# A change to a kernel

A Trainium2 kernel in Tile. Each change is traced through the code before it is run; then its result is given, and at the end why.

## The inputs

From the reference program:

~~~python
D_MODEL = 1024
BATCH = 1
SEQ = 256
DEPTH = 2
GRID_W = 64
ROPE_THETA = 500000.0
Q_BLOCK = 128
A_HEADS = 4
A_HEAD_DIM = 64
A_ROT = A_HEAD_DIM // 4
A_Q = A_HEADS * 2 * A_HEAD_DIM
A_K = A_HEADS * 2 * A_HEAD_DIM
A_V = A_HEADS * 2 * A_HEAD_DIM
B_HEADS = 8
B_NOPE = 64
B_ROPE = 32
B_V = 64
B_Q_RANK = 256
B_KV_RANK = 128
C_HEADS = 16
C_HEAD_DIM = 64
C_WIDTH = C_HEADS * C_HEAD_DIM
NA_ROWS = 8
NA_COLS = 16
N_GROUPS = 4
EXPERTS_PER_GROUP = 8
N_EXPERTS = N_GROUPS * EXPERTS_PER_GROUP
TOP_K = 2
D_EXPERT = 512
MOE_BLOCK = 128
DN_ALPHA = (2 * DEPTH) ** 0.25
DN_BETA = (8 * DEPTH) ** -0.25
LN_EPS = 1e-5
RMS_EPS = 1e-6
EVEN_IN = A_Q + A_K + A_V + B_Q_RANK + B_KV_RANK + B_ROPE
EVEN_SPLITS = (A_Q, A_Q + A_K, A_Q + A_K + A_V, A_Q + A_K + A_V + B_Q_RANK,
               A_Q + A_K + A_V + B_Q_RANK + B_KV_RANK)
EVEN_OUT = A_HEADS * 2 * A_HEAD_DIM + B_HEADS * B_V
N_EVEN = (DEPTH + 1) // 2
N_ODD = DEPTH // 2
DEPTH_2 = 1
D_MIX = D_MODEL
D_LRU = D_MIX // 2
def setup_inputs(seed=0):
    out = dict(first_inputs(seed))
    for name, value in second_inputs(seed + 1).items():
        if name != "x":
            out[name + "_2"] = value
    return out
def setup_inputs(seed=0):
    import zlib
    import numpy as np
    out = dict(_drawn_inputs(seed))
    spreads = {}
    factors = {'even_lam_k2': 3.211,
     'even_subln_g': 5.215,
     'even_q_norm_g': 8.0,
     'even_kv_norm_g': 8.0,
     'odd_rel_bias': 23.407,
     'b_router_group': 4.393,
     'b_router_expert': 6.351,
     'lru_gate_a_b_2': 31.081,
     'lru_gate_x_b_2': 8.0,
     'ret_norm_gain_2': 3.044,
     'ffn_conv_b_2': 4.514,
     'lru_norm_gain_2': 2.892,
     'norm2_gain_2': 3.235}
    for name, (base, spread) in spreads.items():
        noise = np.random.default_rng([zlib.crc32(name.encode()), seed]).standard_normal(out[name].shape)
        drawn = base * np.exp(spread * noise) if base else spread * noise
        out[name] = __import__('jax').numpy.asarray(drawn.astype(out[name].dtype))
    for name, factor in factors.items():
        out[name] = (out[name] * factor).astype(out[name].dtype)
    return out
~~~

## The kernel

This version passes the check below. Parts that the changes do not touch are left out, as marked.

~~~python
import math
from contextlib import ExitStack
import numpy as np
import concourse.bass as bass
import concourse.tile as tile
from concourse import mybir
from concourse.bass import ds
from concourse._compat import with_exitstack
F32 = mybir.dt.float32
F32R = mybir.dt.float32r
BF = mybir.dt.bfloat16
I32 = mybir.dt.int32
# ... lines 13 to 15 left out
ALPHA = 4.0 ** 0.25
LN_EPS = 1e-5
RMS_EPS = 1e-6
NSLOT = 9
# ... lines 20 to 27 left out
CA_W = _o
# ... lines 29 to 45 left out
def two_blocks(ctx, tc, I, out, dbg=None):
# ... lines 47 to 49 left out
    keep = ctx.enter_context(tc.tile_pool(name="keep", bufs=1))
    ringp = ctx.enter_context(tc.tile_pool(name="ring", bufs=NSLOT))
    tiny = ctx.enter_context(tc.tile_pool(name="tiny", bufs=2))
    ca = keep.tile([128, CA_W], F32, name="ca")
    rows = keep.tile([128, 256], F32, name="rows")
    res = keep.tile([128, 2, 1024], F32, name="res")
    thi = keep.tile([128, 8, 256], F32R, name="thi")
    tlo = keep.tile([128, 8, 256], F32R, name="tlo")
    def cav(n):
        o, w = CA[n]
        return ca[:, o:o + w]
    ident = cav("ident")
    nhalf = cav("nhalf")
    chunks = []
    def add_chunk(*loads):
        chunks.append(loads)
        return len(chunks) - 1
    def flat(n, i=None):
        a = I[n] if i is None else I[n][i]
# ... lines 69 to 80 stand in the diff
        for e in range(NE):
            for s in range(2):
                g = wg[l, e].rearrange("(p k) f -> p k f", k=8)[:, 4 * s:4 * s + 4, :]
                u = wu[l, e].rearrange("(p k) f -> p k f", k=8)[:, 4 * s:4 * s + 4, :]
                ix["gu", l, e, s] = add_chunk((slice(0, 2048), "p (k f) -> p k f", g),
                                              (slice(2048, 4096), "p (k f) -> p k f", u))
            d = wd[l, e].rearrange("(k p) d -> p k d", p=128)
            ix["dn", l, e] = add_chunk((slice(0, 4096), "p (k f) -> p k f", d))
    expert_chunks(0)
    for i in range(2):
        ix["odv", i] = flat("od_v", i)
    for i in range(5):
        ix["odq", i] = flat("od_qk", i)
    for i in range(2):
        ix["odo", i] = flat("od_o", i)
    expert_chunks(1)
    ix["cs"] = flat("cs")
    for i in (0, 2, 3, 4, 1, 5):
        ix["in2", i] = flat("in2", i)
    for i in range(2):
        ix["out2", i] = flat("out2", i)
    for i in range(6):
        ix["up", 2 * i] = flat("up", 2 * i)
        ix["down", i] = flat("down", i)
        ix["up", 2 * i + 1] = flat("up", 2 * i + 1)
    ring = {}
    state = {"next": 0, "hold": 0}
    def issue():
        k = state["next"]
        if k >= len(chunks):
            return
        state["next"] += 1
        t = ringp.tile([128, 4096], F32, tag="r", name=f"r{k}")
        for sl, pat, src in chunks[k]:
            d = t[:, sl]
            if pat:
                d = d.rearrange(pat, f=src.shape[2])
            nc.sync.dma_start(d, src)
        ring[k] = t
# ... lines 120 to 125 left out
    def scratch(name, dt=F32):
        return ringp.tile([128, 4096], dt, tag="r", name=name)
# ... lines 128 to 133 left out
    def view(t, o, shape):
        n = 1
        for s in shape:
            n *= s
        a = t[:, o:o + n]
        if len(shape) == 2:
            a = a.rearrange("p (a b) -> p a b", b=shape[1])
        elif len(shape) == 3:
            a = a.rearrange("p (a b c) -> p a b c", b=shape[1], c=shape[2])
        return a
    def dump(name, ap):
        if dbg is not None and name in dbg:
            nc.gpsimd.dma_start(dbg[name], ap)
    def mm3(o, ah, al, bh, bl, first, last):
        nc.tensor.matmul(o, ah, bh, start=first, stop=False)
        nc.tensor.matmul(o, ah, bl, start=False, stop=False)
        nc.tensor.matmul(o, al, bh, start=False, stop=last)
    def split(hi, lo, src):
        nc.scalar.activation(hi, src, AF.Copy)
        nc.vector.tensor_tensor(lo, src, hi.bitcast(F32), op=OP.subtract)
# ... lines 154 to 160 left out
    def bcast_row(ps_pool, name, dst):
        r = ROWS.index(name)
        for h in range(2):
            p = ps_pool.tile([128, 2, 256], F32, tag="b", name="bcp")
            for q in range(2):
                k = r * 4 + h * 2 + q
                nc.tensor.matmul(p[:, q, :], ident[:, k:k + 1].to_broadcast([128, 128]), rows,
                                 start=True, stop=True)
            nc.scalar.activation(dst[:, h * 512:(h + 1) * 512], p.rearrange("p a b -> p (a b)"), AF.Copy)
    def to_T(ps_pool, src, c):
        for g in range(2):
            p = ps_pool.tile([128, 4, 128], F32, tag="b", name="ttp")
            for k in range(4):
                kt = g * 4 + k
                nc.tensor.transpose(p[:, k, :], src[:, kt * 128:(kt + 1) * 128], ident)
            split(thi[:, g * 4:g * 4 + 4, c * 128:(c + 1) * 128],
                  tlo[:, g * 4:g * 4 + 4, c * 128:(c + 1) * 128], p)
    class Pieces:
        def __init__(self, pool, order, nb):
            self.pool, self.ready, self.todo, self.nb = pool, [], list(order), nb
            self.n = 0
            self.fill()
        def buf(self):
            if isinstance(self.pool, list):
                self.n += 1
                t = self.pool[self.n % len(self.pool)]
                return t[:, 0], t[:, 1]
            hi = self.pool.tile([128, 512], F32R, tag="whi", name="whi", bufs=self.nb)
            lo = self.pool.tile([128, 512], F32R, tag="wlo", name="wlo", bufs=self.nb)
            return hi, lo
        def fill(self):
            while self.todo and len(self.ready) < self.nb - 1:
                k, q, n, last = self.todo.pop(0)
                hi, lo = self.buf()
                split(hi[:, :n], lo[:, :n], ring[k][:, q:q + n])
                self.ready.append((hi[:, :n], lo[:, :n]))
                if last:
                    done(k)
        def next(self):
            r = self.ready.pop(0)
            self.fill()
# ... lines 202 to 218 stand in the diff
        for kt in range(8):
            hi, lo = P.next()
            for c in range(2):
                s = slice(c * 128, c * 128 + 128)
                mm3(outs[c], thi[:, kt, s], tlo[:, kt, s], hi, lo, kt == 0, kt == 7)
            if W:
                W.tick()
    def form2(P, o, W=None):
        for q in range(2):
            hi, lo = P.next()
            hv, lv = (a.rearrange("p (k f) -> p k f", k=4) for a in (hi, lo))
            for k in range(4):
                kt = 4 * q + k
# ... lines 232 to 253 stand in the diff
        nmu = tiny.tile([128, 2], F32, name="nmu")
        ss = tiny.tile([128, 2], F32, name="lnss")
        R = {}
        def add(c):
            for h in range(2):
                r = res[:, c, h * 512:(h + 1) * 512]
                v.scalar_tensor_tensor(r, r, scale, outs[c][h], op0=OP.mult, op1=OP.add, accum_out=sums[:, c, h:h + 1])
        def centre(c):
            v.tensor_scalar(nmu[:, c:c + 1], sums[:, c, 0:1], sums[:, c, 1:2], -1.0 / 1024, op0=OP.add, op1=OP.mult)
            nc.scalar.activation(junk, res[:, c, :], AF.Square, bias=nmu[:, c:c + 1], accum_out=ss[:, c:c + 1])
            v.scalar_tensor_tensor(u, res[:, c, :], nmu[:, c:c + 1], g, op0=OP.add, op1=OP.mult)
            R[c] = rstd_of(tiny, ss[:, c:c + 1], 1, 1.0 / 1024, LN_EPS, name="lnr")
        def fin(c):
            for h in range(2):
                f = slice(h * 512, h * 512 + 512)
                v.scalar_tensor_tensor(res[:, c, f], u[:, f], R[c], b[:, f], op0=OP.mult, op1=OP.add)
        add(0)
        centre(0)
        add(1)
        fin(0)
        centre(1)
        if then:
            then(0)
        fin(1)
        if then:
            then(1)
    xh = thi.rearrange("p a b -> p (a b)").rearrange("p (c k q) -> p c k q", c=2, k=8)
    xl = tlo.rearrange("p a b -> p (a b)").rearrange("p (c k q) -> p c k q", c=2, k=8)
    class Route:
        def __init__(self, l, bank, half):
            self.l, self.bank, self.half = l, bank, half
            t = lambda n, w, dt=F32: tiny.tile([128, 2, w], dt, name=n, bufs=1)
            self.L, self.E, self.A = t("rtL", 36), t("rtE", 32), t("rtA", 32, BF)
            self.gm, self.m1 = t("rtg", 1), t("rtm", 1)
        def logits(self, c):
            wr = cav("wr").rearrange("p (l k f) -> p l k f", l=2, k=8)[:, self.l]
            br = cav("br").rearrange("p (l f) -> p l f", l=2)[:, self.l]
# ... lines 291 to 305 left out
        def top(self, c):
            v = nc.vector
            t = lambda n, w: tiny.tile([128, w], F32, name=n)
            G, X = self.L[:, c, 0:4], self.L[:, c, 4:36]
            E, A = self.E[:, c], self.A[:, c]
            gm, m1 = self.gm[:, c], self.m1[:, c]
            v.tensor_tensor(self.L[:, c], self.o[c], self.br, op=OP.add)
            k4, km, pen = t("rt1", 4), t("rt2", 1), t("rt3", 4)
            v.tensor_reduce(gm, G, axis=AX.X, op=OP.max)
            v.scalar_tensor_tensor(k4, G, gm, cav("desc4"), op0=OP.is_equal, op1=OP.mult)
# ... lines 316 to 321 left out
            v.scalar_tensor_tensor(k, E, m1, cav("desc"), op0=OP.is_equal, op1=OP.mult)
# ... lines 323 to 326 left out
            v.scalar_tensor_tensor(k, k, m2, cav("desc"), op0=OP.is_equal, op1=OP.mult)
            v.tensor_reduce(km, k, axis=AX.X, op=OP.max)
            v.scalar_tensor_tensor(A, k, km, o1, op0=OP.is_equal, op1=OP.add)
        def gates(self):
# ... lines 331 to 335 left out
            for c in range(2):
                nc.scalar.activation(eg[:, c], self.L[:, c, 0:4], AF.Exp, bias=ng[:, c], accum_out=sg[:, c])
                nc.scalar.activation(W[:, c], self.E[:, c], AF.Exp, bias=nm[:, c])
            for c in range(2):
                v.tensor_tensor_reduce(out=W[:, c], in0=W[:, c], in1=self.A[:, c], scale=1.0, scalar=0.0,
                                       op0=OP.mult, op1=OP.add, accum_out=den[:, c])
            v.tensor_tensor(den, den, sg, op=OP.mult)
            v.reciprocal(den, den)
# ... lines 344 to 353 stand in the diff
        with ExitStack() as st:
            pool = st.enter_context(tc.tile_pool(name="ev", bufs=1))
            ps = st.enter_context(tc.tile_pool(name="evps", bufs=8, space=PSUM))
# ... lines 357 to 386 stand in the diff
            nc.vector.tensor_tensor(lp, lamv[:, 0:4:2, :], lamv[:, 1:4:2, :], op=OP.mult)
            ls = pool.tile([128, 2], F32, name="ls")
            nc.vector.tensor_reduce(ls, lp, axis=AX.X, op=OP.add)
            le = pool.tile([128, 2], F32, name="le")
            nc.scalar.activation(le, ls, AF.Exp)
            lam = pool.tile([128, 1], F32, name="lam")
            lam0 = 0.8 - 0.6 * math.exp(0.0)
            nc.vector.scalar_tensor_tensor(lam, le[:, 0:1], lam0, le[:, 1:2], op0=OP.add, op1=OP.subtract)
            def rope(dst, src, tab, nh, half, c):
                C = tab[:, c, 0, None, :].to_broadcast([128, nh, 2 * half])
                S = tab[:, c, 1, None, :].to_broadcast([128, nh, 2 * half])
                t = pool.tile([128, 2, nh * 2 * half], F32, tag=f"rope{half}", name="rope", bufs=2)
# ... lines 399 to 401 left out
                nc.vector.tensor_tensor(b, src, S, op=OP.mult)
                nc.vector.tensor_tensor(dst[:, :, 0:half], a[:, :, 0:half], b[:, :, half:], op=OP.add)
                nc.vector.tensor_tensor(dst[:, :, half:], a[:, :, half:], b[:, :, 0:half], op=OP.add)
            ta = cev("ropea").rearrange("p (c s d) -> p c s d", c=2, s=2)
            tb = cev("ropeb").rearrange("p (c s d) -> p c s d", c=2, s=2)
            def qk_evac(j, c, o):
                src = o.rearrange("p (h d) -> p h d", d=64)
                dst = qk_tok[:, j, c, :].rearrange("p (h d) -> p h d", d=64)
                nc.scalar.activation(dst[:, :, 16:], src[:, :, 16:], AF.Copy)
                rope(dst[:, :, 0:16], src[:, :, 0:16], ta, 8, 8, c)
            def qk_T(j, c):
                p = bank([4, 128], "qkp")
                for h in range(4):
                    nc.tensor.transpose(p[:, h, :], qk_tok[:, j, c, h * 128:(h + 1) * 128], ident)
                if c == 0:
                    nc.scalar.activation(qkT[:, j, :, c * 128:(c + 1) * 128], p, AF.Copy)
# ... lines 418 to 420 left out
            def d_scores(h):
                b = [bank([2, 256], f"sc{m}") for m in range(2)]
                for qc in range(2):
                    for m in range(2):
                        s = slice(m * 64, m * 64 + 64)
# ... lines 426 to 432 left out
            def d_soft(h):
                b, mx = SC.pop(h)
                e = ebuf[h % 2]
                s = pool.tile([128, 2, 2], F32, name="dsm", bufs=2)
                for m in range(2):
                    for qc in range(2):
                        nc.scalar.activation(e[:, m, qc, :], b[m][:, qc, :], AF.Exp, scale=0.125,
                                             bias=mx[:, m, qc:qc + 1], accum_out=s[:, m, qc:qc + 1])
                nc.vector.reciprocal(s, s)
                nc.vector.tensor_scalar(s[:, 1, :], s[:, 1, :], lam, None, op0=OP.mult)
                for qc in range(2):
                    nc.vector.tensor_scalar(e[:, 1, qc, :], e[:, 1, qc, :], s[:, 1, qc:qc + 1], None, op0=OP.mult)
                    nc.vector.scalar_tensor_tensor(e[:, 0, qc, :], e[:, 0, qc, :], s[:, 0, qc:qc + 1], e[:, 1, qc, :],
                                                   op0=OP.mult, op1=OP.subtract)
            WT = {}
            def d_T(h):
                e = ebuf[h % 2]
                p = bank([2, 256], "wT")
                for qc in range(2):
                    for kc in range(2):
                        nc.tensor.transpose(p[:, kc, qc * 128:(qc + 1) * 128], e[:, 0, qc, kc * 128:(kc + 1) * 128], ident)
                w = pool.tile([128, 2, 256], F32, name="wTs", bufs=2)
                nc.scalar.activation(w, p, AF.Copy)
                WT[h] = w
            od = []
            def d_out(h):
                w = WT.pop(h)
                if not od:
                    od.extend(bank([4, 128], f"od{c}") for c in range(2))
                for qc in range(2):
                    for kc in range(2):
                        nc.tensor.matmul(od[qc][:, h, :], w[:, kc, qc * 128:(qc + 1) * 128],
                                         v_d[:, kc, h * 128:(h + 1) * 128], start=kc == 0, stop=kc == 1)
            lss = pool.tile([128, 2, 2], F32, name="lss")
            nc.vector.memset(cn[:, :, 384:448], 0.0)
            def l_norm(o):
                for c in range(2):
                    nc.scalar.activation(junk[:, 0:256], o[c][:, 0:256], AF.Square, scale=1.0 / 16, accum_out=lss[:, 0, c:c + 1])
                    nc.scalar.activation(junk[:, 0:128], o[c][:, 256:384], AF.Square, scale=128.0 ** -0.5, accum_out=lss[:, 1, c:c + 1])
                lr = rstd_of(pool, lss.rearrange("p a b -> p (a b)"), 4, 1.0, RMS_EPS, name="lrr")
                for c in range(2):
                    nc.vector.tensor_scalar(cn[:, c, 0:256], o[c][:, 0:256], lr[:, c:c + 1], None, op0=OP.mult)
                    nc.vector.tensor_scalar(cn[:, c, 256:384], o[c][:, 256:384], lr[:, 2 + c:3 + c], None, op0=OP.mult)
                    kr = cn[:, c, 448:480]
                    rope(kr[:, None, :], o[c][:, None, 384:416], tb, 1, 16, c)
                    nc.vector.tensor_copy(cn[:, c, 480:512], kr)
            def l_T(c):
                p = bank([4, 128], "cTp")
                for k in range(4):
                    nc.tensor.transpose(p[:, k, :], cn[:, c, k * 128:(k + 1) * 128], ident)
                s = slice(c * 128, c * 128 + 128)
                for k in range(2):
                    nc.scalar.activation(cT[:, k, s], p[:, k, :], AF.Copy, scale=cev("qn")[:, k:k + 1])
                nc.vector.tensor_scalar(cT[:, 2, s], p[:, 2, :], cev("kvn"), None, op0=OP.mult)
                nc.vector.tensor_copy(cT[:, 3, s], p[:, 3, :])
            def l_v(c):
                uv = ring[ix["lat"]][:, 2560:3072]
                p = bank([512], "lvp")
                nc.tensor.matmul(p, cT[:, 2, c * 128:(c + 1) * 128], uv, start=True, stop=True)
                nc.scalar.activation(v_l[:, c, :], p, AF.Copy)
            qtab = cev("qtab")[:, None, :].to_broadcast([128, 2, 256])
            def l_proj(g):
                lat = ring[ix["lat"]]
                uq, uk = view(lat, 0, [2, 8, 128]), view(lat, 2048, [8, 64])
                d = qkl[g % 2]
                nc.gpsimd.tensor_copy(d[64:128, 1], cT[64:128, 3:4, :].to_broadcast([64, 2, 256]))
                pq = bank([2, 256], "lqp")
                pk = bank([2, 256], "lkp")
                for i in range(2):
                    h = 2 * g + i
                    for k in range(2):
                        nc.tensor.matmul(pq[:, i, :], uq[:, k, h, :], cT[:, k, :], start=k == 0, stop=k == 1)
                    nc.tensor.matmul(pk[0:64, i, :], uk[:, h, :], cT[:, 2, :], start=True, stop=True)
                nc.vector.tensor_tensor(d[:, 0], pq, qtab, op=OP.mult)
                nc.scalar.activation(d[0:64, 1], pk[0:64], AF.Copy)
                if g == 3:
                    done(ix["lat"])
            def a_norm():
                dss = pool.tile([128, 8], F32, name="dss")
                for c in range(2):
                    for h in range(4):
                        nc.scalar.activation(junk[:, 0:128], od[c][:, h, :], AF.Square, accum_out=dss[:, c * 4 + h:c * 4 + h + 1])
                dr = rstd_of(pool, dss, 8, 1.0 / 128, RMS_EPS, post=1.0 - lam0, name="drr")
                for c in range(2):
                    nc.vector.tensor_tensor(a_tok[:, c, :].rearrange("p (h d) -> p h d", h=4), od[c],
                                            dr[:, c * 4:c * 4 + 4, None].to_broadcast([128, 4, 128]), op=OP.mult)
            def a_T(c):
                p = bank([4, 128], "aTp")
                for h in range(4):
                    nc.tensor.transpose(p[:, h, :], a_tok[:, c, h * 128:(h + 1) * 128], ident)
                hi, lo = (t[:, 0:4, c * 128:(c + 1) * 128] for t in (thi, tlo))
                nc.scalar.activation(hi, p, AF.Copy, scale=cev("subln"))
                g = cev("subln")
                for h in range(4):
                    nc.vector.scalar_tensor_tensor(lo[:, h, :], p[:, h, :], g, hi[:, h, :].bitcast(F32),
                                                   op0=OP.mult, op1=OP.subtract)
            LS = 96.0 ** -0.5
            lps = {}
            def l_scores(h):
                d = qkl[h // 2 % 2]
                b = bank([2, 256], "lsc")
                for qc in range(2):
                    nc.tensor.matmul(b[:, qc, :], d[:, 0, h % 2, qc * 128:(qc + 1) * 128], d[:, 1, h % 2, :], start=True, stop=True)
# ... lines 536 to 542 stand in the diff
                                         accum_out=s[:, qc:qc + 1])
                nc.vector.reciprocal(s, s)
# ... lines 545 to 551 stand in the diff
                        nc.tensor.transpose(p[:, kc, qc * 128:(qc + 1) * 128], e[:, qc, kc * 128:(kc + 1) * 128], ident)
                w = pool.tile([128, 2, 256], F32, tag="wTs", name="lpTs", bufs=2)
                if h % 2:
                    nc.scalar.activation(w, p, AF.Copy)
# ... lines 556 to 628 stand in the diff
                issue()
            dump("x1_0", res)
            return R
    R = even()
    if dbg is not None and "x1_0" in dbg:
        return
    def moe(l, R, gname, bname, keep_slots):
        with ExitStack() as st:
            pool = st.enter_context(tc.tile_pool(name=f"mo{l}", bufs=1))
            accp = st.enter_context(tc.tile_pool(name=f"acc{l}", bufs=1, space=PSUM))
            ps = st.enter_context(tc.tile_pool(name=f"mps{l}", bufs=2, space=PSUM))
            def bank(shape, name, tag="b", bufs=2):
                return ps.tile([128] + shape, F32, tag=tag, name=name, bufs=bufs)
            v = nc.vector
            A = R.A
            pp = bank([3, 32], "posp", "y", 1)
            ones = onesb.to_broadcast([128, 128])
            nc.tensor.matmul(pp[:, 0], trib, A[:, 0], start=True, stop=True)
            nc.tensor.matmul(pp[:, 1], ones, A[:, 0], start=True, stop=False)
            nc.tensor.matmul(pp[:, 1], trib, A[:, 1], start=False, stop=True)
            nc.tensor.matmul(pp[:, 2], ones, A[:, 0], start=True, stop=False)
            nc.tensor.matmul(pp[:, 2], ones, A[:, 1], start=False, stop=True)
# ... lines 651 to 658 left out
            def gates():
                W = R.gates()
# ... lines 661 to 666 left out
                nc.gpsimd.tensor_scalar(res, res, ALPHA, None, op0=OP.mult)
# ... lines 668 to 700 left out
            def gather(g, u, tag="b"):
# ... lines 702 to 705 left out
                for i in range(2):
                    kt = 2 * u + i
# ... lines 708 to 715 left out
            def gate_up(e):
# ... lines 717 to 719 left out
                for half in range(2):
                    t = ring[ix["gu", l, e, half]].rearrange("p (m k f) -> p m k f", m=2, k=4)
                    for k in range(4):
                        kt = half * 4 + k
# ... lines 724 to 740 left out
                v.tensor_scalar(t, p, cav("slot"), None, op0=OP.is_equal)
# ... lines 742 to 767 left out
            def overflow():
# ... lines 769 to 778 left out
                with tc.If(n > CAP):
                    for c in range(2):
# ... lines 781 to 787 left out
                        with tc.For_i(0, NE, 1) as e:
                            wg = I["w_gate"][l][ds(e, 1)].rearrange("o (p k) f -> (o p) k f", k=8)
                            wu = I["w_up"][l][ds(e, 1)].rearrange("o (p k) f -> (o p) k f", k=8)
                            wd = I["w_down"][l][ds(e, 1)].rearrange("o (k p) f -> (o p) k f", p=128)
                            v.tensor_copy(oc, over[:, c, ds(e, 1)])
                            for fh in range(2):
                                fs = slice(fh * 256, fh * 256 + 256)
# ... lines 795 to 816 left out
            gb = None
            for e in range(NE):
                if e == NE - 1 - (keep_slots - 1) // 3:
                    state["hold"] = keep_slots
                if e % 4 == 0 and e + 4 >= NE:
                    gb = pool.tile([128, 2, 1024], F32, tag="xg", name="gb", bufs=2)
# ... lines 823 to 846 left out
    def odd():
        with ExitStack() as st:
# ... lines 849 to 851 left out
            def bank(shape, name):
                return ps.tile([128] + shape, F32, tag="b", name=name)
# ... lines 854 to 856 left out
            ohi, olo = view(s2, 0, [8, 256]), view(s2, 2048, [8, 256])
# ... lines 858 to 861 left out
            P = Pieces(pool, order + whole(ix["odo", 0]) + whole(ix["odo", 1]), 5)
# ... lines 863 to 870 left out
            QK, S, PT, ops = {}, {}, {}, {}
# ... lines 872 to 883 left out
            def soft(h):
                b = S.pop(h)
                sb = pool.tile([128, 2, 4, 40], F32, name="ssb", bufs=2)
# ... lines 887 to 904 left out
            def pT(h):
# ... lines 906 to 912 left out
                nc.scalar.activation(w, p, AF.Copy)
                PT[h] = w
            def outp(h):
                w = PT.pop(h)
# ... lines 917 to 919 left out
                s = slice((h % 2) * 64, (h % 2) * 64 + 64)
                for kc in range(2):
                    nc.tensor.matmul(o[s], V[:, kc, h * 64:(h + 1) * 64], w[:, kc, :], start=kc == 0, stop=kc == 1)
                if h % 2 == 1:
                    i = h // 2
                    hi, lo = (t[:, i, :].rearrange("p (r c q) -> p c r q", r=4, c=2) for t in (ohi, olo))
                    split(hi, lo, o.rearrange("p (c r q) -> p c r q", c=2, r=4))
            for hf in range(2):
                o = [bank([512], "vp") for _ in range(2)]
                form1(P, o, W)
                for c in range(2):
                    nc.scalar.activation(V[:, c, hf * 512:(hf + 1) * 512], o[c], AF.Copy)
            L = lambda f, *a: (lambda: f(*a))
            for i in range(8):
                q = pool.tile([128, 2, 256], F32, name="qk", bufs=2)
                o = bank([256], "qp")
                form2(P, o, W)
                nc.scalar.activation(q[:, 0].rearrange("p (c r q) -> p c r q", c=2, r=4),
                                     o.rearrange("p (r c q) -> p c r q", r=4, c=2), AF.Copy, scale=0.125)
                o = bank([256], "kp")
                form2(P, o, W)
                v.tensor_copy(q[:, 1], o)
                QK[i] = q
                at = W.i + 2
                h = 2 * i
                W.add(at, L(scores, i))
                if i:
                    W.add(at, lambda h=h: (soft(h), outp(h - 2)), lambda h=h: (soft(h + 1), outp(h - 1)))
                else:
                    W.add(at, L(soft, 0), L(soft, 1))
# ... lines 950 to 961 stand in the diff
            R.top(1)
            for _ in range(2):
                issue()
            dump("x1_1", res)
            return R
    R = odd()
    if dbg is not None and "x1_1" in dbg:
        return
    moe(1, R, "ln2_g1", "ln2_b1", 6)
    if dbg is not None and "x2_1" in dbg:
        return
    def rms_T(pool, ps, gname, g, u, junk):
# ... lines 974 to 976 left out
        for c in range(2):
            nc.scalar.activation(junk, res[:, c, :], AF.Square, accum_out=ss[:, c:c + 1])
        r = rstd_of(pool, ss, 2, 1.0 / 1024, RMS_EPS, name="rmr")
        for c in range(2):
            nc.vector.scalar_tensor_tensor(u[:, c, :], res[:, c, :], r[:, c:c + 1], g, op0=OP.mult, op1=OP.mult)
            to_T(ps, u[:, c, :], c)
    def mixer2(pool):
        with ExitStack() as st:
            ps = st.enter_context(tc.tile_pool(name="m2ps", bufs=8, space=PSUM))
            v = nc.vector
            def bank(shape, name):
                return ps.tile([128] + shape, F32, tag="b", name=name)
            s = [scratch(f"m{i}") for i in range(4)]
# ... lines 990 to 993 left out
            xpad = view(s[0], 0, [4, 259])
            xc = view(s[0], 1036, [4, 256])
            gl = view(s[0], 2060, [4, 256])
            ta, th, tx, av = (view(s[1], 1024 * i, [4, 256]) for i in range(4))
            qr, kr = (view(s[2], 1024 * i, [4, 256]) for i in range(2))
            vv = view(s[2], 2048, [2, 512])
# ... lines 1000 to 1003 left out
            P = Pieces(wb2, [x for i in (0, 2, 3, 4, 1, 5) for x in whole(ix["in2", i])]
# ... lines 1005 to 1038 left out
            L = lambda f, *a: (lambda: f(*a))
# ... lines 1040 to 1068 left out
            def lru_ss():
                o = bank([256], "ssb")
                ones = cav("ones").to_broadcast([128, 128])
# ... lines 1072 to 1130 left out
            for i in range(4):
                o = bank([256], "xl")
                form2(P, o, W)
                lru_conv(i, o)
                W.add(W.i + 3, L(lru_gate, i), L(lru_a, i))
            for n in range(8):
                o = bank([256], "qk")
                form2(P, o, W)
                raw[n] = pool.tile([128, 256], F32, name="raw", bufs=3)
                nc.scalar.activation(raw[n], o, AF.Copy)
                W.add(W.i + 1, L(rot, n))
                if n == 2:
                    W.add(W.i, L(lru_in, 0), L(lru_in, 1), lru_sqrt)
                if n >= 5:
                    W.add(W.i + 1, L(scores, n - 5))
            W.add(W.i + 2, L(scores, 3))
            for i in range(4):
                W.add(W.i, L(lru_scan, i))
            o = [bank([512], "vp") for _ in range(2)]
            form1(P, o, W)
            for c in range(2):
                nc.scalar.activation(vv[:, c, :], o[c], AF.Copy)
            for h in range(4):
                W.add(W.i + 1, L(ret_out, h))
            W.add(W.i, L(ret_norm, 0), L(ret_norm, 1), L(ret_scale, 0), L(ret_scale, 1))
            for i in range(4):
                o = bank([256], "gl")
                form2(P, o, W)
                nc.scalar.activation(gl[:, i, :], o, AF.Gelu_apprx_tanh)
                W.add(W.i + 1, L(lru_z, i))
            W.add(W.i + 2, lru_ss)
            o = [bank([512], "gp") for _ in range(2)]
            form1(P, o, W)
            W.flush()
            for i in range(4):
                split(thi[:, i, :], tlo[:, i, :], th[:, i, :])
            for c in range(2):
                nc.scalar.activation(gs[:, c, :], o[c], AF.Silu)
# ... lines 1169 to 1179 stand in the diff
                    v.tensor_tensor(r, r, wo[c][h], op=OP.add)
            dump("h2", res)
            rms_T(pool, ps, None, g, u, junk)
            for _ in range(4):
                issue()
    def ffn(pool):
        with ExitStack() as st:
# ... lines 1187 to 1195 left out
            for p in range(25):
                if p < 24:
                    order += whole(ix["up", p // 2])[4 * (p % 2):4 * (p % 2) + 4]
                if p:
                    i = (p - 1) % 4
                    order += whole(ix["down", (p - 1) // 4])[2 * i:2 * i + 2]
            P = Pieces(wb2, order, 7)
            M = {}
            def up(p):
                t = []
                for j in range(2):
                    o = ps.tile([128, 256], F32, tag="b", name="up")
                    form2(P, o)
# ... lines 1209 to 1212 left out
                    t.append(a)
                nc.scalar.activation(t[0], t[0], AF.Gelu_apprx_tanh)
                v.tensor_tensor(t[0], t[0], t[1], op=OP.mult)
                hi = pool.tile([128, 256], F32R, name="mhi", bufs=2)
                lo = pool.tile([128, 256], F32R, name="mlo", bufs=2)
                split(hi, lo, t[0])
                M[p] = (hi, lo)
            def dn(p):
                hi, lo = M.pop(p)
# ... lines 1222 to 1253 left out
def layout(v):
# ... lines 1255 to 1300 left out
    for i in range(2):
        start = np.clip(i * 32 + (p % 32)[:, None] - 8, 0, 48)
        kc = i * 24 + np.arange(40)[None, :]
# ... lines 1304 to 1322 left out
    R = np.zeros((128, 256), f)
# ... lines 1324 to 1367 left out
def kernel(**inputs):
# ... lines 1369 to 1372 left out
    I = {k: nc.dram_tensor(k, a.shape, mybir.dt.from_np(a.dtype), kind="ExternalInput").ap() for k, a in arrays.items()}
# ... lines 1374 to 1378 left out
~~~

## The check

Each version is built for the chip and then run in the instruction-level simulator with its race detector on. The run must end, and the outputs must be finite and agree with the reference within bounds. A version can fail by a data race, a semaphore race, a deadlock, NaN or inf, wrong values, a read of memory that it has not written, or a refusal by the build. The simulator fills memory that was never written with NaN and refuses most reads of bytes that still belong to an earlier tile. Tile gives a tile its slot at its first write; tiles of one tag take their slots in the order in which the code first writes them, while other ready work may be reordered; a deadlock over slots is found when the kernel is built.

## Change 1, to the kernel above

~~~diff
--- before.py
+++ after.py
@@ -69,12 +69,11 @@
         w = a.shape[1]
         return add_chunk((slice(0, w), None, a))
     ix = {}
+    ix["ev", 3] = add_chunk(*((slice(832 * i, 832 * i + 832), None, I["ev_in4"][:, 832 * i:832 * i + 832]) for i in range(4)))
+    ix["lat"] = flat("ev_lat")
     for i in range(3):
-        if i == 2:
-            ix["ev", 3] = flat("ev_in4")
         ix["ev", i] = flat("ev_in", i)
-    ix["lat"] = flat("ev_lat")
-    for i in range(2):
+    for i in (1, 0):
         ix["evo", i] = flat("ev_o", i)
     def expert_chunks(l):
         wg, wu, wd = I["w_gate"], I["w_up"], I["w_down"]
@@ -202,17 +201,19 @@
             return r
     class Weave:
         def __init__(self):
-            self.i, self.q = 0, []
-        def add(self, at, *fns):
+            self.i, self.q = 0, {}
+        def add(self, at, *fns, q=0):
             for f in fns:
-                self.q.append((at, f))
+                self.q.setdefault(q, []).append((at, f))
         def tick(self):
             self.i += 1
-            if self.q and self.q[0][0] <= self.i:
-                self.q.pop(0)[1]()
+            for q in self.q.values():
+                if q and q[0][0] <= self.i:
+                    q.pop(0)[1]()
         def flush(self):
-            while self.q:
-                self.q.pop(0)[1]()
+            for q in self.q.values():
+                while q:
+                    q.pop(0)[1]()
     def whole(k, n=512):
         return [(k, q * n, n, q == 7) for q in range(8)]
     def form1(P, outs, W=None):
@@ -232,22 +233,24 @@
                 mm3(o, hv[:, k], lv[:, k], thi[:, kt], tlo[:, kt], kt == 0, kt == 7)
             if W:
                 W.tick()
-    def form_out(P, outs, half, ah, al, W=None):
-        def mm(c, kt, h, w):
+    def form_out(P, outs, rows, first, last, W=None):
+        def mm(c, k, h, w):
             s = slice(c * 128, c * 128 + 128)
-            mm3(outs[c][h], ah[:, kt, s], al[:, kt, s], *w, kt == 0, kt == 7)
-        for kt in range(4 * half, 4 * half + 4 - 2 * half):
+            mm3(outs[c][h], rows[k][0][:, s], rows[k][1][:, s], *w, first and k == 0, last and k == 3)
+        for k in range(2 if last else 4):
             for h in range(2):
                 w = P.next()
                 for c in range(2):
-                    mm(c, kt, h, w)
+                    mm(c, k, h, w)
                 if W:
                     W.tick()
-        if half:
+        if last:
             w = [P.next() for _ in range(4)]
             for c in range(2):
                 for i in range(4):
-                    mm(c, 6 + i // 2, i % 2, w[i])
+                    mm(c, 2 + i // 2, i % 2, w[i])
+    def rows_of(hi, lo, half):
+        return [(hi[:, k], lo[:, k]) for k in range(4 * half, 4 * half + 4)]
     def add_norm(outs, scale, u, g, b, junk, then=None):
         v = nc.vector
         sums = tiny.tile([128, 2, 2], F32, name="sums")
@@ -344,10 +347,9 @@
             for c in range(2):
                 v.tensor_scalar(W[:, c], W[:, c], den[:, c], None, op0=OP.mult)
             return W
-    nc.sync.dma_start(res[:, 0, :], I["x"][0:128, :])
-    nc.sync.dma_start(res[:, 1, :], I["x"][128:256, :])
-    nc.scalar.dma_start(ca, I["ca"])
-    nc.scalar.dma_start(rows, I["rows"])
+    nc.sync.dma_start(ident, I["ca"][:, 0:128])
+    for c in range(2):
+        nc.sync.dma_start(res[:, c, :], I["x"][c * 128:(c + 1) * 128, :])
     trib = keep.tile([128, 128], BF, name="trib")
     onesb = keep.tile([128, 1], BF, name="onesb")
     def even():
@@ -357,30 +359,32 @@
             def bank(shape, name):
                 return ps.tile([128] + shape, F32, tag="b", name=name)
             ce = pool.tile([128, CE_W], F32, name="ce")
-            nc.scalar.dma_start(ce, I["ce"])
             def cev(n):
                 o, w = CE[n]
                 return ce[:, o:o + w]
-            sa = scratch("sa")
-            sb = scratch("sb")
-            for _ in range(NSLOT - 2):
+            sa, sb, sc = scratch("sa"), scratch("sb"), scratch("sc")
+            so = scratch("so", F32R)
+            issue()
+            nc.sync.dma_start(ce, I["ce"])
+            nc.sync.dma_start(ca[:, 128:], I["ca"][:, 128:])
+            for _ in range(NSLOT - 5):
                 issue()
+            nc.sync.dma_start(rows, I["rows"])
             qk_tok = view(sa, 0, [2, 2, 512])
+            ebuf = [view(sa, 1024 * i, [2, 2, 256]) for i in range(2)]
             qkT = view(sa, 2048, [2, 4, 256])
-            cT = view(sa, 0, [4, 256])
-            v_l = view(sa, 1024, [2, 512])
-            qkl = [view(sa, 2048 + 1024 * i, [2, 2, 256]) for i in range(2)]
-            v_d = view(sb, 0, [2, 512])
-            a_tok = v_d
-            cn = view(sb, 1024, [2, 512])
-            ebuf = [view(sb, 2048 + 1024 * i, [2, 2, 256]) for i in range(2)]
+            v_d = a_tok = view(sb, 0, [2, 512])
+            v_l = view(sb, 1024, [2, 512])
+            cn = view(sb, 2048, [2, 512])
+            elat = [view(sb, 2048 + 512 * i, [2, 256]) for i in range(4)]
+            cT = view(sc, 0, [4, 256])
+            qkl = [view(sc, 1024 + 1024 * i, [2, 2, 256]) for i in range(2)]
+            lhi, llo = view(so, 0, [4, 256]), view(so, 1024, [4, 256])
             junk = pool.tile([128, 256], F32, name="junk")
             for c in range(2):
                 to_T(ps, res[:, c, :], c)
-            nc.vector.tensor_copy(trib, cav("tri"))
-            nc.vector.tensor_copy(onesb, cav("ones"))
-            P = Pieces(pool, whole(ix["ev", 0]) + whole(ix["ev", 1]) + whole(ix["ev", 3], 416) + whole(ix["ev", 2])
-                       + whole(ix["evo", 0]) + whole(ix["evo", 1]), 5)
+            P = Pieces(pool, whole(ix["ev", 3], 416) + whole(ix["ev", 0]) + whole(ix["ev", 1]) + whole(ix["ev", 2])
+                       + whole(ix["evo", 1]) + whole(ix["evo", 0]), 5)
             W = Weave()
             lamv = cev("lam").rearrange("p (a b) -> p a b", b=64)
             lp = junk[:, 0:128].rearrange("p (a b) -> p a b", b=64)
@@ -536,7 +540,7 @@
                 mx = pool.tile([128, 2], F32, name="lmx", bufs=2)
                 nc.vector.tensor_reduce(mx, b, axis=AX.X, op=OP.max)
                 nc.vector.tensor_scalar(mx, mx, -LS, None, op0=OP.mult)
-                e = ebuf[h % 2][:, h // 2 % 2]
+                e = elat[h % 4]
                 s = pool.tile([128, 2], F32, name="lsm", bufs=2)
                 for qc in range(2):
                     nc.scalar.activation(e[:, qc, :], b[:, qc, :], AF.Exp, scale=LS, bias=mx[:, qc:qc + 1],
@@ -545,7 +549,7 @@
                 for qc in range(2):
                     nc.vector.tensor_scalar(e[:, qc, :], e[:, qc, :], s[:, qc:qc + 1], None, op0=OP.mult)
             def l_pT(h):
-                e = ebuf[h % 2][:, h // 2 % 2]
+                e = elat[h % 4]
                 p = bank([2, 256], "lpT")
                 for qc in range(2):
                     for kc in range(2):
@@ -556,73 +560,51 @@
                 else:
                     nc.vector.tensor_copy(w, p)
                 WT[h] = w
-            def l_out(h):
-                w = WT.pop(h)
-                if h % 2 == 0:
-                    lps[h // 2] = bank([256], "lop")
-                o = lps[h // 2]
-                s = slice((h % 2) * 64, (h % 2) * 64 + 64)
+            def l_out(g):
+                o = bank([256], "lop")
+                w = [WT.pop(2 * g + i) for i in range(2)]
                 for kc in range(2):
-                    nc.tensor.matmul(o[s], v_l[:, kc, h * 64:(h + 1) * 64], w[:, kc, :], start=kc == 0, stop=kc == 1)
-                if h % 2 == 1:
-                    split(thi[:, 4 + h // 2, :], tlo[:, 4 + h // 2, :], o)
+                    for i in range(2):
+                        h = 2 * g + i
+                        nc.tensor.matmul(o[i * 64:i * 64 + 64], v_l[:, kc, h * 64:(h + 1) * 64], w[i][:, kc, :],
+                                         start=kc == 0, stop=kc == 1)
+                split(lhi[:, g, :], llo[:, g, :], o)
             L = lambda f, *a: (lambda: f(*a))
+            B = lambda *fs: (lambda: [f() for f in fs])
+            o = [bank([416], "hl") for _ in range(2)]
+            form1(P, o, W)
+            nc.vector.tensor_copy(trib, cav("tri"))
+            nc.vector.tensor_copy(onesb, cav("ones"))
+            l_norm(o)
+            S, T, O, PR = (lambda h: L(l_scores, h)), (lambda h: L(l_pT, h)), (lambda g: L(l_out, g)), (lambda g: L(l_proj, g))
+            W.add(W.i + 3, B(L(l_T, 0), L(l_T, 1)))
+            W.add(W.i + 5, B(PR(0), L(l_v, 0)), B(S(0), L(l_v, 1)), S(1), PR(1), T(0), S(2), T(1), B(S(3), O(0)),
+                  PR(2), T(2), S(4), T(3), B(S(5), O(1)), PR(3), T(4), S(6), T(5), B(S(7), O(2)), T(6), T(7), O(3))
             for j in range(2):
                 o = [bank([512], "hq") for _ in range(2)]
                 form1(P, o, W)
                 for c in range(2):
                     qk_evac(j, c, o[c])
-                W.add(W.i + 3, L(qk_T, j, 0), L(qk_T, j, 1))
-            W.add(W.i + 4, L(d_scores, 0), L(d_soft, 0), L(d_scores, 1), L(d_soft, 1), L(d_T, 0))
-            o = [bank([416], "hl") for _ in range(2)]
-            form1(P, o, W)
-            l_norm(o)
-            W.add(W.i + 2, L(d_T, 1), L(d_scores, 2), L(d_soft, 2), L(d_scores, 3), L(l_T, 0), L(l_T, 1))
+                W.add(W.i + 3 - j, L(qk_T, j, 0), L(qk_T, j, 1), q=1)
+            D = lambda h: B(L(d_scores, h), L(d_soft, h))
+            W.add(W.i + 4, D(0), D(1), L(d_T, 0), D(2), L(d_T, 1), q=1)
             o = [bank([512], "hv") for _ in range(2)]
             form1(P, o, W)
             for c in range(2):
                 nc.scalar.activation(v_d[:, c, :], o[c], AF.Copy)
+            W.add(W.i + 1, D(3), L(d_out, 0), L(d_T, 2), L(d_out, 1), L(d_T, 3), L(d_out, 2), L(d_out, 3), a_norm, q=1)
+            W.add(0, B(L(a_T, 0), L(a_T, 1)), q=1)
+            mo = [[bank([512], "mo") for _ in range(2)] for _ in range(2)]
+            form_out(P, mo, rows_of(lhi, llo, 0), True, False, W)
             W.flush()
-            l_proj(0)
-            d_soft(3)
-            d_out(0)
-            d_out(1)
-            d_T(2)
-            for c in range(2):
-                l_v(c)
-            l_scores(0)
-            d_T(3)
-            d_out(2)
-            l_scores(1)
-            l_proj(1)
-            d_out(3)
-            a_norm()
-            l_pT(0)
-            l_scores(2)
-            l_out(0)
-            for c in range(2):
-                a_T(c)
-            gb = view(sb, 2048, [2, 1024])
-            mo = [[bank([512], "mo") for _ in range(2)] for _ in range(2)]
-            for h in range(1, 8):
-                W.add(0, L(l_pT, h))
-                if h == 1:
-                    W.add(0, L(l_proj, 2))
-                if h == 3:
-                    W.add(0, L(l_proj, 3))
-                if h + 2 < 8:
-                    W.add(0, L(l_scores, h + 2))
-                W.add(0, L(l_out, h))
-            for _ in range(4):
-                W.tick()
-            form_out(P, mo, 0, thi, tlo, W)
-            W.flush()
+            for _ in range(2):
+                issue()
+            gb = view(sa, 0, [2, 1024])
             bcast_row(ps, "ln1_g0", gb[:, 0, :])
             bcast_row(ps, "ln1_b0", gb[:, 1, :])
-            dump("catT", thi.bitcast(F32))
-            form_out(P, mo, 1, thi, tlo)
+            form_out(P, mo, rows_of(thi, tlo, 0), False, True)
             R = Route(0, bank, lambda: pool.tile([128, 2, 256], F32, tag="wTs", name="xT", bufs=2))
-            add_norm(mo, ALPHA, sa[:, 0:1024], gb[:, 0, :], gb[:, 1, :], sa[:, 1024:2048], R.logits)
+            add_norm(mo, ALPHA, sa[:, 2048:3072], gb[:, 0, :], gb[:, 1, :], sa[:, 3072:4096], R.logits)
             R.top(0)
             R.top(1)
             for _ in range(2):
@@ -950,12 +932,12 @@
                 W.add(at, lambda h=h: (pT(h), pT(h + 1)))
             mo = [[bank([512], "mo") for _ in range(2)] for _ in range(2)]
             W.add(0, L(outp, 14), L(outp, 15))
-            form_out(P, mo, 0, ohi, olo, W)
+            form_out(P, mo, rows_of(ohi, olo, 0), True, False, W)
             W.flush()
             gb = view(s1, 2048, [2, 1024])
             bcast_row(ps, "ln1_g1", gb[:, 0, :])
             bcast_row(ps, "ln1_b1", gb[:, 1, :])
-            form_out(P, mo, 1, ohi, olo)
+            form_out(P, mo, rows_of(ohi, olo, 1), False, True)
             R = Route(1, bank, lambda: pool.tile([128, 2, 256], F32, tag="pTs", name="xT", bufs=2))
             add_norm(mo, ALPHA, s1[:, 0:1024], gb[:, 0, :], gb[:, 1, :], s1[:, 1024:2048], R.logits)
             R.top(0)
@@ -1169,11 +1151,11 @@
                 W.add(W.i + 2, L(ret_gate, c))
             W.add(W.i + 2, L(ret_T, 0), L(ret_T, 1))
             wo = [[bank([512], "wo") for _ in range(2)] for _ in range(2)]
-            form_out(P, wo, 0, thi, tlo, W)
+            form_out(P, wo, rows_of(thi, tlo, 0), True, False, W)
             W.flush()
             bcast_row(ps, "n2", g)
             bcast_row(ps, "fin", fing)
-            form_out(P, wo, 1, thi, tlo)
+            form_out(P, wo, rows_of(thi, tlo, 1), False, True)
             for c in range(2):
                 for h in range(2):
                     r = res[:, c, h * 512:(h + 1) * 512]
~~~

### Trace

1. Hunks in order, without judgement.
- Chunk order is now ev3 (four 832-column loads), lat, ev0, ev1, ev2, evo1, evo0.
- `Weave` holds a dict of queues, and each tick pops at most one item per queue.
- `form_out` takes row lists with `first`/`last`; `rows_of` builds the lists.
- The early loads are split: ident, x, then ce, the rest of ca, and rows.
- `even()` takes four ring scratches sa, sb, sc, so, with new views (ebuf in sa, elat over cn in sb, cT/qkl in sc, lhi/llo in so).
- `l_scores`/`l_pT` use `elat[h % 4]`, and `l_out(g)` pops two entries of `WT`.
- The schedule of `even()` is rewritten: latent work in queue 0, differential work in queue 1.
- `odd` and `mixer2` call the new `form_out`.

2. Chunk ev3: 4 × 832 = 3328 = 8 × 416, which matches `whole(ix["ev", 3], 416)`, and columns 0..3328 fit in 4096. The split load covers all that is read.

3. Does `nc.sync.dma_start(ident, I["ca"][:, 0:128])` fill the right columns? `ident` is `ca[:, o:o+w]`, and the lines that set `CA` are left out. With offset 0, the later `ca[:, 128:]` load completes the tile. Nothing printed contradicts offset 0, so no finding rests here.

4. Ring slots: 4 scratches + 1 + `NSLOT - 5` = 4 chunks make 9. Later chunks are presumably issued from `done`, whose body is left out. The two issues after `W.flush()` come when sb, sc and so have had their last use. The two at the end follow sa. In program order the count stays within 9.

5. Overlaps in the scratches. qk_tok and ebuf both cover sa 0..2048; the `qk_T(1, c)` items stand ahead of `D(0)` in queue 1, so the reads are traced before the overwrite. cn covers sb 2048..3072, as do elat[0] and elat[1]; both `l_T` precede `S(0)`. v_d is 0..1024 and v_l 1024..2048, so they are disjoint. `a_norm` writes a_tok over v_d after the fourth `d_out`. cT ends at 1024, and qkl runs 1024..3072 in sc. lhi/llo fill 0..2048 of so. gb takes sa 0..2048, while u and junk take 2048..4096. Tile orders the WAR pairs.

6. `form_out` flags: the first call runs k = 0..3 with `first and k == 0`. The second runs k = 0, 1, then `2 + i // 2` = 2, 3, and stops at k == 3. Each bank gets one start and one stop. Piece order in `even()` is evo1, then evo0, agreeing with lhi rows first (old kt 4..7) and thi rows 0..3 second, provided each flat holds four row blocks of two halves; it has 8 pieces, which fits.

7. The two queues by hand. Each `form1` gives 8 ticks.
- hl: ticks 1..8 with empty queues. Then `W.i + 3` = 11 for l_T, and `W.i + 5` = 13 for the list.
- Queue 0: 13 PR0+l_v0, 14 S0+l_v1, 15 S1, 16 PR1, 17 T0, 18 S2, 19 T1, 20 S3+O0, 21 PR2, 22 T2, 23 S4, 24 T3, 25 S5+O1, 26 PR3, 27 T4, 28 S6, 29 T5, 30 S7+O2, 31 T6, 32 T7, 33 O3.
- Queue 1: hq j=0 covers ticks 9..16, so its qk_T run at 19 and 20. j=1 covers 17..24, so its qk_T run at 26 and 27. `W.i + 4` = 28: D0 28, D1 29, d_T(0) 30, D2 31, d_T(1) 32.
- hv covers 25..32, then `W.add(W.i + 1, D(3), L(d_out, 0), ...)` gives D3 33, d_out(0) 34.

8. Do the keys of the shared dict `WT` collide? At tick 30 O2 pops 4 and 5, then d_T(0) sets key 0. Tick 31 sets 6, tick 32 sets 7 and 1, tick 33 pops 6 and 7. Keys 0..3 of the latent side were popped by tick 25. No entry is overwritten.

9. Do their tiles fit, though? `d_T` writes `pool.tile([128, 2, 256], F32, name="wTs", bufs=2)`; `l_pT` writes `pool.tile(..., tag="wTs", name="lpTs", bufs=2)`. Is the untagged one under the tag "wTs"? `Route` makes L, E, A, gm and m1 through one lambda with only `name=n` and `bufs=1`, all live together with different contents; that works only if the name serves as the tag. So both helpers share two slots.

10. Live "wTs" tiles by tick. Ticks 17..29: at most two (T0 and T1 until O0; T2 and T3 until O1; T4 and T5 until O2). Tick 30: O2 empties them, then d_T(0) writes w_d0: 1. Tick 31: T6 writes w_l6: 2, full. Tick 32: T7 must write w_l7 as a third, and d_T(1) a fourth. The old straight-line order kept d_T(0) and d_T(1) to two tiles, consumed before d_T(2) and d_T(3), and finished d_out(3) before l_pT(0).

11. Can a slot come free for w_l7? w_l6 is released only after `l_out(3)`, which reads w_l7 too: its second matmul of kc=0 uses `w[1]`. w_d0 is released after `d_out(0)` at tick 34. Might those matmuls be moved ahead of w_l7, since v_d and w_d0 do not depend on it?

12. `d_out(0)` first-writes `bank([4, 128], "od0")` and "od1", of PSUM tag "b". At tick 33 queue 0 runs before queue 1, so O3's `bank([256], "lop")`, also tag "b", is first written before them. First writes within a tag keep code order. The lop bank's kc=0, i=0 matmul reads only w_l6, so that first write alone needs no w_l7.

13. That narrows the tag argument, so the tiles between lop and od must be counted. They are the two banks of D(3). Ahead of lop stands d_T(1)'s bank "wT" at tick 32: it is released only when its copy into w_d1, the fourth "wTs" tile, is done, and that copy comes after w_l7's. T7's bank "lpT" is likewise held until w_l7 is written. So with w_l7 blocked, tag "b" holds lpT7, wT1, mo[0][0], mo[1][0] (k=0, h=0), and lop (its split needs the i=1 matmul): 5. D(3)'s sc0 and sc1 make 7, and are released after d_soft(3).

14. After tick 33 comes k=0, h=1: mo[0][1] and mo[1][1]. Total held: lpT7, wT1, lop and four mo = 7. od0 takes the eighth. od1 needs a ninth, and no held bank is released without w_l7. `d_out(0)` writes `od[1]` with w_d0 at qc=1, so w_d0 cannot be released.

15. The cycle: w_l7's copy waits for w_d0's slot; w_d0 waits for the qc=1 matmuls on od1; od1 waits for a bank among lpT7, wT1 and lop (all waiting for w_l7) and four mo banks, which stay held until `add_norm`. Moreover mo's later rows read lhi[3], which needs O3. It is closed whatever ready work is moved.

16. The remaining call sites, `odd` and `mixer2`, use `rows_of(…, 0)` and `rows_of(…, 1)`, the same rows as before. Nothing is found there.

17. Weighing: ident's offset is unseen but plausible. The slot shortage follows from printed counts and stands on every schedule, and the build looks for it before any value exists. The forecast is a deadlock over the two "wTs" slots, met when the kernel is built.

Verdict before the run: it deadlocks (chance of passing: 6 in 100).

### Result

The version deadlocked.

~~~text
DeadlockException: Deadlock detected!
Tile r11_1073 (needed by I-1074, InstDMACopy from kernel.py::117) is waiting for a slot of tag 'r' of pool 'ring' (bufs=9); all of that tag's slots are held by r10_970, r5_193, r6_321, r7_501, r8_676, r9_712, sa_83, sb_84, so_86.
Tile lpTs_880 (needed by I-881, InstActivation from kernel.py::559) is waiting for a slot of tag 'wTs' of pool 'ev' (bufs=2); all of that tag's slots are held by lpTs_842, wTs_825.
If the tiles on a line above must be live at the same time, raise bufs= for their tag or give some of them another tag.
  line 1357, in kernel: with tile.TileContext(nc) as tc:
~~~

## Trying a fix

Steps 9 to 11 of the trace found it: `lpTs_880` is T7's copy, and both "wTs" slots are held by `lpTs_842` (T6) and `wTs_825` (`d_T(0)`). The 'r' line follows from it: `so_86` holds `lhi`, and `r11_1073` is issued behind that stalled work.

~~~diff
--- before.py
+++ after.py
@@ -456,5 +456,5 @@
                     for kc in range(2):
                         nc.tensor.transpose(p[:, kc, qc * 128:(qc + 1) * 128], e[:, 0, qc, kc * 128:(kc + 1) * 128], ident)
-                w = pool.tile([128, 2, 256], F32, name="wTs", bufs=2)
+                w = view(sc, 3072 + 512 * (h % 2), [2, 256])
                 nc.scalar.activation(w, p, AF.Copy)
                 WT[h] = w
~~~

The differential weights move to `sc` columns 3072 to 4096, past `qkl`, so "wTs" holds only latent tiles, at most two, and SBUF does not grow. `d_out(0)` at tick 34 precedes `d_T(2)` at 35, and `d_out(1)` at 36 precedes `d_T(3)` at 37. `sc` now lasts to `d_out(3)`, still before the two later issues. PSUM peaks at four mo, two od and two more, exactly eight. The remaining risk is a hidden fault in left-out lines, such as the offset of `ident`. Chance of passing: 85 in 100.

The patched version passed the check.

The run confirms that the patch closes the deadlock; it was not run on a chip. It cures the fault, since `d_T` no longer takes a "wTs" slot. The forecast's "only latent tiles" is false: `Route` also makes `xT` under that tag, later. The reading of the 'r' line partly guesses at `done`, which is left out. The price is that `sc` stays in use to `d_out(3)`, so its ring slot frees later.

## Why change 1 failed

Tiles of one tag share its slots whatever their names, as the message shows, and a slot comes back only after its holder's last reader. Before the change, `d_out(3)` preceded `l_pT(0)` in straight-line code, so the two helpers never competed. Where ready work may move, that readers stand later in code does not alone close the cycle. The message does not say what kept `d_out(0)` from running ahead; steps 12 to 15 give one route, by count.

On a chip. The build stops while the instructions are being ordered, so no program exists and nothing reaches a chip.

The trace in hindsight. The forecast was right, and by the real cause; step 10 decided it. One sentence of step 13 is false as written: the banks first written between lop and od0 are not only the two of D(3), but also mo[0][1] and mo[1][1]. Step 14 adds them, so the count of nine stands.

The tick table recounts correctly: T6 31, T7 32, O3 33, d_out(0) 34. Step 9's shared tag is confirmed by the message. Steps 12 to 15 close the cycle through a ninth bank of tag "b". The message names no such waiter, so that route is unconfirmed; the pair that holds the slots is the same either way.

Step 3 (ident's offset), step 4 (when later chunks are issued) and step 6 (layout of the output chunks) rested on left-out lines; the patched version keeps those parts of the change and passes.

To carry over. When two straight-line schedules are woven into separate queues, list by tick every live tile of each tag they share, across helpers that name it differently, and, where they outnumber the slots, check that a holder's last reader can run before the first write that needs its slot.
